# A change to a kernel

A Trainium2 kernel in Tile. Each change is traced through the code before it is run; then its result is given, and at the end why.

## The inputs

From the reference program:

~~~python
D_MODEL = 2048
BATCH = 1
SEQ = 256
DEPTH = 1
HEAD_DIM = 128
MIXER_HEADS = D_MODEL // 256
BRANCH_WIDTH = MIXER_HEADS * HEAD_DIM
N_BRANCHES = 3
FOX_HEADS = MIXER_HEADS
FOX_HEAD_DIM = HEAD_DIM
FOX_W = FOX_HEADS * FOX_HEAD_DIM
Q_BLOCK = 128
MLA_HEADS = MIXER_HEADS
MLA_Q_RANK = D_MODEL // 4
MLA_KV_RANK = D_MODEL // 4
MLA_NOPE_DIM = 128
MLA_ROPE_DIM = 64
MLA_V_DIM = 128
ROPE_THETA = 10000.0
GDN_HEADS = MIXER_HEADS
GDN_HEAD_DIM = HEAD_DIM
GDN_W = GDN_HEADS * GDN_HEAD_DIM
GDN_CONV = 4
GDN_CHUNK = 64
D_FF = 4 * D_MODEL
EPS = 1e-6
IN_SPLIT_SIZES = (FOX_W, FOX_W, FOX_W, FOX_HEADS,
                  MLA_Q_RANK, MLA_KV_RANK, MLA_ROPE_DIM,
                  3 * GDN_W, GDN_W, GDN_HEADS, GDN_HEADS,
                  N_BRANCHES * D_MODEL)
D_IN = sum(IN_SPLIT_SIZES)
kernel_name = 'hybrid_fox_mla_gdn_gated_parallel_block'
_drawn_inputs = setup_inputs
def setup_inputs(seed: int = 0) -> dict:
    key = jax.random.key(seed)
    ks = jax.random.split(key, 20)
    nrm = lambda k, shape, fan_in: jax.random.normal(k, shape, jnp.float32) * (fan_in ** -0.5)
    gain = lambda k, shape: 1.0 + 0.02 * jax.random.normal(k, shape, jnp.float32)
    dt = jnp.exp(jax.random.uniform(ks[10], (DEPTH, GDN_HEADS), jnp.float32,
                                    minval=math.log(1e-3), maxval=math.log(1e-1)))
    return {
        'x': jax.random.normal(ks[0], (BATCH, SEQ, D_MODEL), jnp.float32),
        'attn_norm': gain(ks[1], (DEPTH, D_MODEL)),
        'w_in': nrm(ks[2], (DEPTH, D_MODEL, D_IN), D_MODEL),
        'fox_fgate_bias': 2.0 + 0.5 * jax.random.normal(ks[3], (DEPTH, FOX_HEADS), jnp.float32),
        'mla_q_norm': gain(ks[4], (DEPTH, MLA_Q_RANK)),
        'mla_kv_norm': gain(ks[5], (DEPTH, MLA_KV_RANK)),
        'w_mla_uq': nrm(ks[6], (DEPTH, MLA_Q_RANK, MLA_HEADS, MLA_NOPE_DIM + MLA_ROPE_DIM), MLA_Q_RANK),
        'w_mla_ukv': nrm(ks[7], (DEPTH, MLA_KV_RANK, MLA_HEADS, MLA_NOPE_DIM + MLA_V_DIM), MLA_KV_RANK),
        'gdn_conv': nrm(ks[8], (DEPTH, GDN_CONV, 3 * GDN_W), GDN_CONV),
        'gdn_a_log': jnp.log(jax.random.uniform(ks[9], (DEPTH, GDN_HEADS), jnp.float32, minval=1.0, maxval=16.0)),
        'gdn_dt_bias': dt + jnp.log(-jnp.expm1(-dt)),
        'gdn_out_norm': gain(ks[11], (DEPTH, GDN_HEAD_DIM)),
        'w_branch': nrm(ks[12], (DEPTH, N_BRANCHES, BRANCH_WIDTH, D_MODEL), BRANCH_WIDTH),
        'w_out': nrm(ks[13], (DEPTH, D_MODEL, D_MODEL), D_MODEL),
        'mlp_norm': gain(ks[14], (DEPTH, D_MODEL)),
        'w_up': nrm(ks[15], (DEPTH, D_MODEL, D_FF), D_MODEL),
        'w_down': nrm(ks[16], (DEPTH, D_FF, D_MODEL), D_FF),
        'final_norm': gain(ks[17], (D_MODEL,)),
    }
def setup_inputs(seed=0):
    import zlib
    import numpy as np
    out = dict(_drawn_inputs(seed))
    spreads = {}
    factors = {'attn_norm': 4.028,
     'mla_q_norm': 24.116,
     'mla_kv_norm': 25.509,
     'gdn_out_norm': 21.669,
     'mlp_norm': 12.03,
     'final_norm': 22.374,
     'fox_fgate_bias': 2.991}
    for name, (base, spread) in spreads.items():
        noise = np.random.default_rng([zlib.crc32(name.encode()), seed]).standard_normal(out[name].shape)
        drawn = base * np.exp(spread * noise) if base else spread * noise
        out[name] = __import__('jax').numpy.asarray(drawn.astype(out[name].dtype))
    for name, factor in factors.items():
        out[name] = (out[name] * factor).astype(out[name].dtype)
    return out
~~~

## The kernel

This version passes the check below. Parts that the changes do not touch are left out, as marked.

~~~python
import math
from contextlib import ExitStack, contextmanager
from itertools import chain
import numpy as np
import concourse.bass as bass
import concourse.tile as tile
from concourse import mybir
from concourse._compat import with_exitstack
F32 = mybir.dt.float32
F32R = mybir.dt.float32r
I32 = mybir.dt.int32
AF = mybir.ActivationFunctionType
ALU = mybir.AluOpType
AX = mybir.AxisListType
P = 128
DM = 2048
S = 256
NH = 8
HD = 128
DFF = 8192
EPS = 1e-6
NEG = -1.0e30
C_FQ, C_FK, C_FV, C_FF = 0, 1024, 2048, 3072
C_CQ, C_CKV, C_KPE = 3080, 3592, 4104
C_GQKV, C_GZ, C_GB, C_GA, C_GATE = 4168, 7240, 8264, 8272, 8280
# ... lines 26 to 32 stand in the diff
    j = np.arange(P)
    c[:, K_ID:K_ID + P] = np.eye(P, dtype=np.float32)
    c[:, K_U:K_U + P] = (j[:, None] <= j[None, :])
    c[:, K_MASK + P:K_MASK + 2 * P] = np.where(j[None, :] > j[:, None], np.float32(-NEG), np.float32(0))
    inv = np.float32(10000.0) ** (-np.arange(0, 64, 2, dtype=np.float32) / np.float32(64))
    ang = np.arange(S, dtype=np.float32)[:, None] * inv[None, :].astype(np.float32)
    c[:, K_COS:K_COS + 64] = np.cos(ang).astype(np.float32).reshape(2, P, 32).transpose(1, 0, 2).reshape(P, 64)
    c[:, K_SIN:K_SIN + 64] = np.sin(ang).astype(np.float32).reshape(2, P, 32).transpose(1, 0, 2).reshape(P, 64)
    ti = np.zeros((2, 64, 16, 32), np.float32)
    for h in range(2):
        for k in range(16):
            ti[h, :, k, h * 16 + k] = 1.0
    c[:, K_TI:] = ti.reshape(P, 512)
    return c
@with_exitstack
def decoder_kernel(ctx: ExitStack, tc: tile.TileContext, x, attn_norm, w_in, fox_fgate_bias, mla_q_norm,
# ... lines 49 to 51 left out
    V, A, PE, G = nc.vector, nc.scalar, nc.tensor, nc.gpsimd
    x, out = x[0], out[0]
    w_in, w_uq, w_ukv = w_in[0], w_mla_uq[0], w_mla_ukv[0]
    def pool(name, bufs, space=None):
        if space is None:
            return ctx.enter_context(tc.tile_pool(name=name, bufs=bufs))
        return ctx.enter_context(tc.tile_pool(name=name, bufs=bufs, space=space))
# ... lines 59 to 65 left out
    dp = pool("dp", 1, bass.MemoryType.DRAM)
    cnt = [0]
    def nm(s):
        cnt[0] += 1
        return f"{s}_{cnt[0]}"
    def big(s, dt=F32, tag="m8"):
        return mp.tile([P, 2048], dt, tag=tag, name=nm(s), bufs=13 if tag == "m8" else 1)
    def t2(s="t2", dt=F32):
        return tp.tile([P, 512], dt, tag="t2", name=nm(s), bufs=8)
    def me(s):
        return tp.tile([P, 512], F32, tag="me", name=nm(s), bufs=3)
    def psx(s="px"):
        return px.tile([P, 512], F32, tag="px", name=nm(s))
    def small(shape, s="sm"):
        return sp.tile(shape, F32, tag=nm(s), name=nm(s))
    cst = cp.tile([P, K_W], F32, tag="cst", name="cst")
    nc.sync.dma_start(out=cst[:, 0:P], in_=consts[:, 0:P])
    ident = cst[:, K_ID:K_ID + P]
# ... lines 84 to 88 left out
    xs = [big(f"x{t}") for t in range(2)]
# ... lines 90 to 93 left out
    for src, r, n in ((mlp_norm, 0, 16), (mla_q_norm, 16, 4), (mla_kv_norm, 20, 4)):
        nc.gpsimd.dma_start(out=gv[1][r:r + n, :], in_=src[0].rearrange("(a p) -> a p", p=P))
    gcol = cp.tile([P, 40], F32, tag="gcol", name="gcol")
    warm = psx("warm")
    for _ in range(WARM):
        PE.matmul(warm[:, 0:P], lhsT=ones, rhs=ones, start=True, stop=True)
    def gains(g, c, n):
        p = psx("gv")
        PE.transpose(p[:, 0:n], gv[g], ident[0:n, 0:n])
        V.tensor_copy(out=gcol[:, c:c + n], in_=p[:, 0:n])
    gains(0, 0, 16)
    sel = cp.tile([P, 264], F32R, tag="sel", name="sel")
    def selectors():
        f = t2("sel")
        V.memset(f, 0.0)
        V.memset(f[:, 0:264].rearrange("p (j c) -> p j c", c=33)[:, :, 0:1], 1.0)
        V.tensor_copy(out=sel, in_=f[:, 0:264])
    def transpose_pair(src, ct0, kt0, g0, H, L):
        pv = psx("tr").rearrange("p (a b) -> p a b", a=2)
        for a in range(2):
            for t in range(2):
                PE.transpose(pv[:, a, t * P:(t + 1) * P], src(t, ct0 + a), ident)
        for a in range(2):
            g = gcol[:, g0 + a:g0 + a + 1]
            hh = H(kt0 + a)
            A.activation(out=hh, in_=pv[:, a, :], func=AF.Copy, scale=g)
            V.scalar_tensor_tensor(out=L(kt0 + a), in0=pv[:, a, :], scalar=g, in1=hh.bitcast(F32),
                                   op0=ALU.mult, op1=ALU.subtract)
    def hl_pair(s):
        h = [big(s + "H", F32R).rearrange("p (k t) -> p k t", t=S) for _ in range(2)]
        l = [big(s + "L", F32R).rearrange("p (k t) -> p k t", t=S) for _ in range(2)]
        return (lambda k: h[k // 8][:, k % 8, :]), (lambda k: l[k // 8][:, k % 8, :]), h, l
    uH, uL, _, _ = hl_pair("u")
    def rsqrt_(dst, src, n, s):
# ... lines 128 to 131 left out
        V.tensor_scalar(out=yi.bitcast(I32), in0=src.bitcast(I32), scalar1=1, scalar2=None, op0=ALU.logical_shift_right)
        V.tensor_scalar(out=h, in0=src, scalar1=-0.5, scalar2=None, op0=ALU.mult)
        V.tensor_scalar(out=y.bitcast(I32), in0=yi.bitcast(I32), scalar1=-1, scalar2=0x5F3759DF, op0=ALU.mult, op1=ALU.add)
        for it in range(3):
# ... lines 136 to 140 left out
            V.scalar_tensor_tensor(out=dst if it == 2 else y, in0=t, scalar=1.5, in1=y, op0=ALU.add, op1=ALU.mult)
    ssx = small([P, 2, 4], "ssx")
    def x_prep():
# ... lines 144 to 151 left out
        for t in range(2):
            for q in range(4):
                j = t2("junk")
                A.activation(out=j, in_=xs[t][:, q * 512:(q + 1) * 512], func=AF.Square, accum_out=ssx[:, t, q:q + 1])
# ... lines 156 to 158 left out
    def rstd_of(ss, parts, n, s, r=None):
        m = small([P, 2], s + "m")
        V.tensor_reduce(out=m, in_=ss, axis=AX.X, op=ALU.add)
        V.tensor_scalar(out=m, in0=m, scalar1=1.0 / n, scalar2=EPS, op0=ALU.mult, op1=ALU.add)
        r = small([P, 2], s + "r") if r is None else r
        rsqrt_(r, m, 2, s)
        return r
    rstd = small([P, 2], "rstd")
    CK = 2
    pending = []
    anchor = []
    @contextmanager
    def behind():
        with ExitStack() as st:
            for i in anchor:
                st.enter_context(tc.issue_after(i))
            yield
    def later(steps, f):
        pending.append([steps, f])
# ... lines 178 to 186 stand in the diff
        ks = {}
        order = [(bi, kc) for bi in range(len(blocks)) for kc in range(0, KT, CK)]
        if pair:
            order.sort(key=lambda o: (max(o[0], 1), o[0] < 2 and o[1] >= LATE))
        for bi, kc in order:
            c0, n = blocks[bi]
            if kc == 0:
                ks[bi] = [pm.tile([P, 512], F32, tag="mm", name=nm("mm")) for _ in range(2)]
            ps = ks[bi]
            raw = wp.tile([P, CK, 512], F32, tag="raw", name=nm("raw"), bufs=4)
            r0 = row0 + kc * P
            nc.sync.dma_start(out=raw[:, :, :n], in_=W[r0:r0 + CK * P, c0:c0 + n].rearrange("(k p) n -> p k n", p=P))
            wh = wp.tile([P, CK, 512], F32R, tag="wh", name=nm("wh"), bufs=3)
            wl = wp.tile([P, CK, 512], F32R, tag="wl", name=nm("wl"), bufs=3)
            h = A.copy(out=wh[:, :, :n], in_=raw[:, :, :n])
# ... lines 202 to 211 left out
            if kc + CK == KT:
                for t in range(2):
                    evac(bi, t, ps[t][:, :n])
            yield
    def gemm_first(W, c0, n, evac):
        ps = [[pl.tile([P, 512], F32, tag=tag, name=nm(tag)) for _ in range(2)] for pl, tag in ((pm, "mm"), (px, "px"))]
        for k in range(16):
            raw = wp.tile([P, CK * 512], F32, tag="raw", name=nm("raw"), bufs=4)
            nc.sync.dma_start(out=raw[:, :2 * n], in_=W[k * P:(k + 1) * P, c0:c0 + 2 * n])
            wh = wp.tile([P, CK * 512], F32R, tag="wh", name=nm("wh"), bufs=3)
            wl = wp.tile([P, CK * 512], F32R, tag="wl", name=nm("wl"), bufs=3)
            A.copy(out=wh[:, :2 * n], in_=raw[:, :2 * n])
# ... lines 224 to 233 left out
        for b in range(2):
            for t in range(2):
                evac(b, t, ps[b][t][:, :n])
        yield
    def run(*gens):
        for g in gens:
            for _ in g:
                pass
    def weave(main, side, free=False):
        for _ in main:
            if free:
                next(side, None)
            else:
                with behind():
                    next(side, None)
    def wait(n):
        return range(n)
# ... lines 251 to 255 left out
    def w_cols(blocks, evac):
        return gemm(by_tile(uH), by_tile(uL), w_in, 0, 16, blocks, evac)
    def split_blocks(c0, c1):
# ... lines 259 to 261 left out
        while c0 < c1:
            r.append((c0, min(w, c1 - c0)))
            c0 += w
        return r
    evc = [0]
    def scaled_evac(o, i, t):
        evc[0] += 1
        if evc[0] % 2:
            A.activation(out=o, in_=i, func=AF.Copy, scale=rstd[:, t:t + 1])
        else:
            V.tensor_scalar(out=o, in0=i, scalar1=rstd[:, t:t + 1], scalar2=None, op0=ALU.mult)
    def ev_copy(o, i):
        evc[0] += 1
        if evc[0] % 2:
# ... lines 276 to 281 stand in the diff
    dtb, alog, fbias, onorm = vec[:, 0:8], vec[:, 8:16], vec[:, 16:24], vec[:, 24:24 + HD]
    def load_vectors():
        nc.sync.dma_start(out=cw_r, in_=gdn_conv[0].rearrange("j (c p) -> (j c) p", p=P))
        for src, o, n in ((gdn_dt_bias, 0, 8), (gdn_a_log, 8, 8), (fox_fgate_bias, 16, 8), (gdn_out_norm, 24, HD)):
            nc.sync.dma_start(out=vec[:, o:o + n], in_=src.broadcast_to([P, n]))
        for _ in wait(4):
            yield
        selectors()
        p = psx("cw")
        PE.transpose(p[:, 0:96], cw_r, ident[0:96, 0:96])
        V.tensor_copy(out=cw, in_=p[:, 0:96])
        yield
    def softplus_parts(z, n, s):
        ab = small([P, n], s + "a")
        V.scalar_tensor_tensor(out=ab, in0=z, scalar=-1.0, in1=z, op0=ALU.mult, op1=ALU.max)
        e = small([P, n], s + "e")
        A.activation(out=e, in_=ab, func=AF.Exp, scale=-1.0)
        d = small([P, n], s + "d")
        V.tensor_scalar(out=d, in0=e, scalar1=2.0, scalar2=None, op0=ALU.add)
        V.reciprocal(out=d, in_=d)
        r = small([P, n], s + "r")
        V.tensor_tensor(out=r, in0=e, in1=d, op=ALU.mult)
        r2 = small([P, n], s + "q")
        V.tensor_tensor(out=r2, in0=r, in1=r, op=ALU.mult)
        p = small([P, n], s + "p")
        V.tensor_scalar(out=p, in0=r2, scalar1=2.0 / 17, scalar2=2.0 / 15, op0=ALU.mult, op1=ALU.add)
        for k in (13, 11, 9, 7, 5, 3, 1):
            V.tensor_tensor(out=p, in0=p, in1=r2, op=ALU.mult)
            V.tensor_scalar(out=p, in0=p, scalar1=2.0 / k, scalar2=None, op0=ALU.add)
        V.tensor_tensor(out=p, in0=p, in1=r, op=ALU.mult)
        return p, e
    def bc(ap, n):
        return ap.unsqueeze(2).broadcast_to(list(ap.shape) + [n])
    def attention(logits, bias, vtile, o):
        blk = (slice(0, P), slice(P, 384))
        pp, pT = {}, {}
        def weights(h):
            ps = psx("lg")
            logits(h, ps)
            sl = t2("sl")[:, 0:384]
            p = t2("pp")[:, 0:384]
            st = tp.tile([P, 6], F32, tag="st", name=nm("st"), bufs=6)
            for t, r in enumerate(blk):
                V.tensor_tensor_reduce(out=sl[:, r], in0=ps[:, r], in1=bias(h, t), scale=1.0, scalar=3.0e38,
                                       op0=ALU.add, op1=ALU.min, accum_out=st[:, t:t + 1])
            for t, r in enumerate(blk):
                A.activation(out=p[:, r], in_=sl[:, r], func=AF.Exp, scale=-1.0, bias=st[:, t:t + 1], accum_out=st[:, 2 + t:3 + t])
            V.reciprocal(out=st[:, 4:6], in_=st[:, 2:4])
            for t, r in enumerate(blk):
                V.tensor_scalar(out=p[:, r], in0=p[:, r], scalar1=st[:, 4 + t:5 + t], scalar2=None, op0=ALU.mult)
            pp[h] = p
        def turn(h):
            pt = psx("pT")
            for b in range(3):
                PE.transpose(pt[:, b * P:(b + 1) * P], pp[h][:, b * P:(b + 1) * P], ident)
            pT[h] = t2("pT")[:, 0:384]
            A.copy(out=pT[h], in_=pt[:, 0:384])
        def values(h):
            po = psx("po")
            hs = slice(h * P, (h + 1) * P)
            PE.matmul(po[:, 0:S], lhsT=vtile[:, 0, hs], rhs=pT[h][:, 0:S], start=True, stop=False)
            PE.matmul(po[:, P:S], lhsT=vtile[:, 1, hs], rhs=pT[h][:, S:384], start=False, stop=True)
            A.copy(out=o[:, h, :], in_=po[:, 0:S])
        for i in range(NH + 4):
            if i < NH:
                weights(i)
            if 0 <= i - 2 < NH:
                turn(i - 2)
# ... lines 350 to 353 left out
    def spill(o, s):
        d = dp.tile([P, 2048], F32, tag=s, name=s)
        nc.gpsimd.dma_start(out=d, in_=o.rearrange("p h t -> p (h t)"))
        return d
    lat = big("lat", tag="m8a").rearrange("p (t c) -> p t c", t=2)
    latk = sp.tile([P, 2, 72], F32, tag="latk", name="latk")
    blocks = split_blocks(C_FF, C_GQKV)
    def lat_evac(bi, t, ps):
        c0, n = blocks[bi]
# ... lines 363 to 366 left out
    def latent(off, gain0, s):
        ss = small([P, 2, 1], s + "ss")
        for t in range(2):
            j = t2("junk")
            A.activation(out=j, in_=lat[:, t, off:off + 512], func=AF.Square, accum_out=ss[:, t, :])
        r = rstd_of(ss, 1, 512, s)
        cn = [t2(s + "n") for _ in range(2)]
# ... lines 374 to 376 left out
        HL = big("cHL", F32R).rearrange("p (a k t) -> p a k t", a=2, k=4)
# ... lines 378 to 384 left out
    def load_split(src, n):
        r = []
        for k in range(2):
            raw = wp.tile([P, CK, 512], F32, tag="raw", name=nm("raw"), bufs=4)
            src(raw, k)
            wh = wp.tile([P, CK, 512], F32R, tag="wh", name=nm("wh"), bufs=3)
            wl = wp.tile([P, CK, 512], F32R, tag="wl", name=nm("wl"), bufs=3)
            A.copy(out=wh, in_=raw)
# ... lines 393 to 395 left out
    def by_token(w, H, L, t):
        ps = psx("bt")
# ... lines 398 to 404 left out
    def by_feature(w, H, L, dst, scale):
        for a in range(2):
            ps = psx("bf").rearrange("p (a t) -> p a t", a=2)
# ... lines 408 to 414 left out
            if scale == 1.0:
                ev_copy(dst[:, 2 * a:2 * a + 2, :], ps)
            else:
                A.activation(out=dst[:, 2 * a:2 * a + 2, :], in_=ps, func=AF.Copy, scale=scale)
    def load_heads(w, h0, h1, d0, d1):
        def f(raw, k):
            d = raw.rearrange("p k (h d) -> p k h d", h=h1 - h0)
            for kk in range(2):
                r0 = k * S + kk * P
                nc.sync.dma_start(out=d[:, kk], in_=w[r0:r0 + P, h0:h1, d0:d1])
        return load_split(f, 512)
    def rope(dst, src, t, nh):
        c = cos[:, t, :].unsqueeze(1).broadcast_to([P, nh, 32])
        s = sin[:, t, :].unsqueeze(1).broadcast_to([P, nh, 32])
        a, b = (z.rearrange("p (h j) -> p h j", j=32)[:, 0:nh, :] for z in (lambda q: (q[:, 0:256], q[:, 256:512]))(t2("ro")))
        x1, x2 = src[:, :, 0:32], src[:, :, 32:64]
        V.tensor_tensor(out=a, in0=x1, in1=c, op=ALU.mult)
        V.tensor_tensor(out=b, in0=x2, in1=s, op=ALU.mult)
        V.tensor_tensor(out=dst[:, :, 0:32], in0=a, in1=b, op=ALU.subtract)
        a, b = (z.rearrange("p (h j) -> p h j", j=32)[:, 0:nh, :] for z in (lambda q: (q[:, 0:256], q[:, 256:512]))(t2("ro")))
        V.tensor_tensor(out=a, in0=x2, in1=c, op=ALU.mult)
        V.tensor_tensor(out=b, in0=x1, in1=s, op=ALU.mult)
        V.tensor_tensor(out=dst[:, :, 32:64], in0=a, in1=b, op=ALU.add)
    kpT = sp.tile([P, S], F32, tag="kpT", name="kpT")
    qpT = big("qpT").rearrange("p (h t) -> p h t", t=S)
    G.memset(qpT, 0.0)
    prep = []
    def mla_prep():
        pk = psx("pk")
        for t in range(2):
            kr = tp.tile([P, 2, 64], F32, tag="kr", name=nm("kr"), bufs=2)
            rope(kr[:, 0:1, :], latk[:, t, 8:72].unsqueeze(1), t, 1)
            V.tensor_copy(out=kr[:, 1, :], in_=kr[:, 0, :])
            PE.transpose(pk[:, t * P:(t + 1) * P], kr.rearrange("p a b -> p (a b)"), ident)
        V.tensor_copy(out=kpT, in_=pk[:, 0:S])
# ... lines 450 to 454 left out
    def mla_proj():
        cH, cL = prep[0]
        knT = big("knT", tag="m8b").rearrange("p (h t) -> p h t", t=S)
# ... lines 458 to 460 left out
        vt = big("mv").rearrange("p (t c) -> p t c", t=2)
        for g in range(2):
            w = load_heads(w_ukv, 4 * g, 4 * g + 4, 128, 256)
            for t in range(2):
                ev_copy(vt[:, t, g * 512:(g + 1) * 512], by_token(w, cH, cL, t))
            yield
        cH, cL = prep[1]
        qnT = big("qnT", tag="m8a").rearrange("p (h t) -> p h t", t=S)
# ... lines 469 to 472 left out
        qrs = [t2("qr") for _ in range(2)]
# ... lines 474 to 478 left out
    def mla():
        knT, vt, qnT = mt["knT"], mt["vt"], mt["qnT"]
        yield
        for t in range(2):
            qr = mt["qr"][t]
            pq = psx("pq").rearrange("p (a t) -> p a t", a=4)
            for a in range(4):
                PE.transpose(pq[:, a, :], qr[:, a * P:(a + 1) * P], ident)
            for e in range(2):
                r = slice(64 * e, 64 * e + 64)
                qv = qpT[r].rearrange("p (a e) t -> p e a t", e=2)[:, e]
                A.activation(out=qv[:, :, t * P:(t + 1) * P], in_=pq[r], func=AF.Copy, scale=sc)
        o = big("om").rearrange("p (h t) -> p h t", t=S)
        def logits(h, ps):
            PE.matmul(ps[:, 0:P], lhsT=qnT[:, h, 0:P], rhs=knT[:, h, 0:P], start=True, stop=False)
            PE.matmul(ps[:, 0:P], lhsT=qpT[:, h, 0:P], rhs=kpT[:, 0:P], start=False, stop=True)
            PE.matmul(ps[:, P:384], lhsT=qnT[:, h, P:], rhs=knT[:, h, :], start=True, stop=False)
            PE.matmul(ps[:, P:384], lhsT=qpT[:, h, P:], rhs=kpT, start=False, stop=True)
        yield
        yield from attention(logits, lambda h, t: cst[:, K_MASK + P:K_MASK + S] if t == 0 else cst[:, K_MASK:K_MASK + S], vt, o)
        spilled["mla"] = spill(o, "om_d")
        yield
# ... lines 501 to 522 stand in the diff
        for t in range(2):
            V.scalar_tensor_tensor(out=z[:, t, :], in0=latk[:, t, 0:8], scalar=-1.0, in1=fbias, op0=ALU.mult, op1=ALU.subtract)
        zf = z.rearrange("p t h -> p (t h)")
        lp, _ = softplus_parts(zf, 16, "sf")
        nl = small([P, 16], "nl")
        V.scalar_tensor_tensor(out=nl, in0=zf, scalar=0.0, in1=lp, op0=ALU.max, op1=ALU.add)
        yield
        pc = psx("fc")
        PE.matmul(pc[:, 0:16], lhsT=U, rhs=nl, start=True, stop=False)
        PE.matmul(pc[:, 8:16], lhsT=ones, rhs=nl[:, 0:8], start=False, stop=True)
        yield
        ncum = small([P, 16], "ncum")
        V.tensor_copy(out=ncum, in_=pc[:, 0:16])
        yield
        pr = psx("fr")
        PE.transpose(pr[0:16, 0:P], ncum, ident)
        rT = sp.tile([16, P], F32, tag="frT", name="frT")
        V.tensor_scalar(out=rT, in0=pr[0:16, 0:P], scalar1=-1.0, scalar2=None, op0=ALU.mult)
        fd = dp.tile([8, 2, P], F32, tag="fd", name="fd")
        for t in range(2):
            nc.gpsimd.dma_start(out=fd[:, t, :], in_=rT[8 * t:8 * t + 8, :])
        rows = big("frow")
        nc.gpsimd.dma_start(out=rows, in_=fd.rearrange("h t p -> (h t p)").unsqueeze(0).broadcast_to([P, 2048]))
        fx.update(ncum=ncum, rows=rows.rearrange("p (h s) -> p h s", s=S))
        yield
    def fox():
        ncum, rows = fx["ncum"], fx["rows"]
        o = big("of").rearrange("p (h t) -> p h t", t=S)
        def logits(h, ps):
            PE.matmul(ps[:, 0:P], lhsT=fqT[:, h, 0:P], rhs=fkT[:, h, 0:P], start=True, stop=True)
            PE.matmul(ps[:, P:384], lhsT=fqT[:, h, P:], rhs=fkT[:, h, :], start=True, stop=True)
        def bias(h, t):
            n = P if t == 0 else S
            b = t2("fb")[:, 0:n]
            V.scalar_tensor_tensor(out=b, in0=rows[:, h, 0:n], scalar=ncum[:, t * 8 + h:t * 8 + h + 1],
                                   in1=(cst[:, K_MASK + P:K_MASK + S] if t == 0 else cst[:, K_MASK:K_MASK + S]),
                                   op0=ALU.add, op1=ALU.add)
            return b
        yield
        yield from attention(logits, bias, fv, o)
        spilled["fox"] = spill(o, "of_d")
        yield
    kq = [big("kq").rearrange("p (h w t) -> p h w t", h=4, w=2) for _ in range(2)]
    vtok = big("vtok", tag="m8b").rearrange("p (t c) -> p t c", t=2)
    gx = {}
    def gqkv_evac(bi, t, ps):
        e = me("gq")
        scaled_evac(e, ps, t)
# ... lines 571 to 601 stand in the diff
        def f(bi, t, ps):
            c0, n = blocks[bi]
            z0, z1 = c0 - C_GZ, min(c0 + n, C_GB) - C_GZ
            A.activation(out=zg[:, t, z0:z1], in_=ps[:, 0:z1 - z0], func=AF.Silu, scale=rstd[:, t:t + 1])
            if c0 + n > C_GB:
                V.tensor_scalar(out=gba[:, t, :], in0=ps[:, z1 - z0:n], scalar1=rstd[:, t:t + 1], scalar2=None, op0=ALU.mult)
        return f
    zblocks = split_blocks(C_GZ, C_GATE)
    def gdn():
        V.tensor_tensor(out=zg.rearrange("p t (h d) -> p (t h) d", d=HD), in0=zg.rearrange("p t (h d) -> p (t h) d", d=HD),
                        in1=onorm.unsqueeze(1).broadcast_to([P, 16, HD]), op=ALU.mult)
        z = small([P, 2, 2, 8], "gz")
        V.tensor_tensor(out=z[:, 0], in0=gba[:, :, 8:16], in1=dtb.unsqueeze(1).broadcast_to([P, 2, 8]), op=ALU.add)
        V.tensor_copy(out=z[:, 1], in_=gba[:, :, 0:8])
# ... lines 616 to 618 left out
        V.scalar_tensor_tensor(out=ng, in0=zf[:, 0:16], scalar=0.0, in1=lp[:, 0:16], op0=ALU.max, op1=ALU.add)
        ea = small([P, 8], "ea")
        A.activation(out=ea, in_=alog, func=AF.Exp)
        gl = small([P, 2, 8], "gl")
        V.scalar_tensor_tensor(out=gl, in0=ng.rearrange("p (t h) -> p t h", t=2), scalar=-1.0,
                               in1=ea.unsqueeze(1).broadcast_to([P, 2, 8]), op0=ALU.mult, op1=ALU.mult)
        beta = small([P, 16], "beta")
        V.tensor_scalar(out=beta, in0=zf[:, 16:32], scalar1=0.0, scalar2=None, op0=ALU.min)
        A.activation(out=beta, in_=beta, func=AF.Exp)
        b1 = small([P, 16], "b1")
        V.tensor_scalar(out=b1, in0=e[:, 16:32], scalar1=1.0, scalar2=None, op0=ALU.add)
        V.reciprocal(out=b1, in_=b1)
        V.tensor_tensor(out=beta, in0=beta, in1=b1, op=ALU.mult)
        yield
        glf = gl.rearrange("p t h -> p (t h)")
        pc = psx("pc")
# ... lines 635 to 637 left out
        V.tensor_copy(out=gc, in_=pc[:, 0:24])
        yield
        pr = psx("pr")
        PE.transpose(pr[0:16, 0:P], gc[:, 0:16], ident)
        gcT = sp.tile([16, P], F32, tag="gcT", name="gcT")
        V.tensor_copy(out=gcT, in_=pr[0:16, 0:P])
        gcd = dp.tile([16 * P], F32, tag="gcd", name="gcd")
        nc.gpsimd.dma_start(out=gcd.rearrange("(a b) -> a b", a=16), in_=gcT)
        E = big("E")
        yield
        nc.gpsimd.dma_start(out=E, in_=gcd.unsqueeze(0).broadcast_to([P, 16 * P]))
        Ev = E.rearrange("p (u i) -> p u i", u=16)
        for _ in wait(7):
            yield
        for g in range(0, 16, 4):
            for u in range(g, g + 4):
                V.tensor_scalar(out=Ev[:, u, :], in0=Ev[:, u, :], scalar1=gc[:, u:u + 1], scalar2=0.0, op0=ALU.subtract, op1=ALU.min)
            A.activation(out=Ev[:, g:g + 4, :], in_=Ev[:, g:g + 4, :], func=AF.Exp)
            V.tensor_tensor(out=Ev[:, g:g + 4, :], in0=Ev[:, g:g + 4, :], in1=U.unsqueeze(1).broadcast_to([P, 4, P]), op=ALU.mult)
            yield
        ex = small([P, 16], "ex")
        V.tensor_tensor(out=ex[:, 0:8], in0=gc[:, 16:24], in1=gc[:, 0:8], op=ALU.subtract)
# ... lines 660 to 665 stand in the diff
            for h in range(4):
                j = 4 * g + h
                sq = t2("sq")
                A.activation(out=sq, in_=kq[g][:, h].rearrange("p w t -> p (w t)"), func=AF.Square)
                qh, ql = t2("sqH", F32R), t2("sqL", F32R)
                A.copy(out=qh, in_=sq)
                V.tensor_tensor(out=ql, in0=sq, in1=qh.bitcast(F32), op=ALU.subtract)
                if h % 2:
                    yield
                PE.matmul(pn[0:32, :], lhsT=sel[:, 32 * j:32 * j + 32], rhs=qh, start=(j == 0), stop=False)
                PE.matmul(pn[0:32, :], lhsT=sel[:, 32 * j:32 * j + 32], rhs=ql, start=False, stop=(j == 7))
        yield
        A.copy(out=nT, in_=pn[0:8, :])
        yield
        pc = psx("pnT")
        for a in range(4):
            PE.transpose(pc[:, 8 * a:8 * a + 8], nT[:, a * P:(a + 1) * P], ident[0:8, 0:8])
        nrm = small([P, 32], "nrm")
        V.tensor_scalar(out=nrm, in0=pc[:, 0:32], scalar1=EPS, scalar2=None, op0=ALU.add)
# ... lines 685 to 687 left out
        V.tensor_tensor(out=nk, in0=nrm[:, 0:16], in1=rn[:, 0:16], op=ALU.mult)
        s = small([P, 16], "s")
        V.tensor_tensor(out=s, in0=rn[:, 0:16], in1=rn[:, 0:16], op=ALU.mult)
        V.tensor_tensor(out=s, in0=s, in1=beta, op=ALU.mult)
        ns = small([P, 16], "ns")
        V.tensor_scalar(out=ns, in0=s, scalar1=-1.0, scalar2=None, op0=ALU.mult)
        yield
        XT = Ev
        AT = big("AT").rearrange("p (u i) -> p u i", u=16)
        for t in range(2):
            for g in range(4):
                pg = psx("pg").rearrange("p (h w i) -> p h w i", h=2, w=2)
                for hh in range(2):
                    h = 2 * g + hh
                    kk = kq[h // 4]
# ... lines 703 to 709 left out
        nd = dp.tile([4, 16, 32, 32], F32, tag="nd", name="nd")
        for b in range(4):
            nc.gpsimd.dma_start(out=nd[b].rearrange("u j i -> j u i"), in_=XT[32 * b:32 * b + 32, :, 32 * b:32 * b + 32])
        for _ in wait(3):
            yield
        NT = big("NT", tag="m8a")
# ... lines 716 to 719 left out
        for _ in wait(3):
# ... lines 721 to 724 left out
        tmp = t2("fs").rearrange("p (c j) -> p c j", c=16)
        for i in range(1, 32):
            V.tensor_tensor(out=tmp[:, :, 0:i + 1], in0=T[:, :, 0:i + 1],
                            in1=Nb[:, 0:i + 1, i].unsqueeze(1).broadcast_to([P, 16, i + 1]), op=ALU.mult)
            V.tensor_reduce(out=T[:, :, i], in_=tmp[:, :, 0:i + 1], axis=AX.X, op=ALU.add)
            if i % 2 or i > 12:
                yield
        td = dp.tile([P, 16, 32], F32, tag="td", name="td")
        nc.gpsimd.dma_start(out=td, in_=T)
        DT = big("DT")
        G.memset(DT, 0.0)
        DT = DT.rearrange("p (u i) -> p u i", u=16)
        for _ in wait(2):
# ... lines 738 to 743 left out
        for _ in wait(7):
            yield
        D, OD = (big(z, tag="m8").rearrange("p (u i) -> p u i", u=16) for z in ("D", "OD"))
# ... lines 747 to 750 left out
        def blocks_of(w, k0, m0, lhsT, rhs, dst, s):
            per = 512 // w
            for u0 in range(0, 16, per):
                p = psx(s).rearrange("p (u i) -> p u i", i=w)[m0:m0 + w]
# ... lines 755 to 757 left out
                ev_copy(dst[m0:m0 + w, u0:u0 + n, :], p[:, 0:n, :])
# ... lines 759 to 776 left out
        kS_ = big("kS").rearrange("p (a h d) -> p a h d", a=2, h=8)
        kt0, S1 = kS_[:, 0], kS_[:, 1]
        for g in range(2):
            pt = psx("k0").rearrange("p (h d) -> p h d", h=4)
            for h in range(4):
                PE.transpose(pt[:, h, :], kq[g][:, h, 0, 0:P], ident)
            A.copy(out=kt0[:, 4 * g:4 * g + 4, :], in_=pt)
        R = vtok.rearrange("p t (h d) -> p (t h) d", d=HD)
        V.tensor_tensor(out=R, in0=R, in1=bc(nk, HD), op=ALU.mult)
        yield
        og = R
        def quad(f, s):
            p = psx(s).rearrange("p (u i) -> p u i", u=4)
# ... lines 790 to 792 left out
        def q4(s):
            return t2(s).rearrange("p (u d) -> p u d", u=4)
        for t in range(2):
            qs, vv = {}, {}
            gu = [(g, t * 8 + 4 * g, slice(t * 8 + 4 * g, t * 8 + 4 * g + 4)) for g in range(2)]
            if t == 1:
                for g, u0, u in gu:
                    p = quad(lambda o, k: PE.matmul(o, lhsT=kq[g][:, k, 0, P:], rhs=S1[:, 4 * g + k, :], start=True, stop=True), "kS")
# ... lines 801 to 811 left out
            if t == 0:
                for g, u0, u in gu:
# ... lines 814 to 817 left out
                    A.copy(out=S1[:, 4 * g:4 * g + 4, :], in_=p)
            for g, u0, u in gu:
                if t == 1:
                    p = quad(lambda o, k: PE.matmul(o, lhsT=kq[g][:, k, 1, P:], rhs=S1[:, 4 * g + k, :], start=True, stop=True), "qS")
# ... lines 822 to 824 left out
                if t == 0:
                    ev_copy(og[:, u, :], p)
                else:
                    V.tensor_tensor(out=og[:, u, :], in0=qs, in1=p, op=ALU.add)
# ... lines 829 to 831 left out
        A.activation(out=sq, in_=og, func=AF.Square)
        V.tensor_reduce(out=ms, in_=sq, axis=AX.X, op=ALU.add)
        c = small([P, 16], "c")
        V.tensor_scalar(out=c, in0=rn[:, 16:32], scalar1=HD ** -0.5, scalar2=None, op0=ALU.mult)
        V.tensor_tensor(out=ms, in0=ms, in1=c, op=ALU.mult)
        V.tensor_tensor(out=ms, in0=ms, in1=c, op=ALU.mult)
        V.tensor_scalar(out=ms, in0=ms, scalar1=1.0 / HD, scalar2=EPS, op0=ALU.mult, op1=ALU.add)
# ... lines 839 to 841 left out
        V.tensor_tensor(out=f, in0=f, in1=c, op=ALU.mult)
        V.tensor_tensor(out=og, in0=og, in1=bc(f, HD), op=ALU.mult)
        V.tensor_tensor(out=og, in0=og, in1=zg.rearrange("p t (h d) -> p (t h) d", d=HD), op=ALU.mult)
        yield
        yield
        H = big("ogH", F32R).rearrange("p (h t) -> p h t", t=S)
        L = big("ogL", F32R).rearrange("p (h t) -> p h t", t=S)
        for t in range(2):
            for g in range(2):
                p = quad(lambda o, k: PE.transpose(o, og[:, t * 8 + 4 * g + k, :], ident), "oT")
                hh = H[:, 4 * g:4 * g + 4, t * P:(t + 1) * P]
                A.copy(out=hh, in_=p)
# ... lines 854 to 856 left out
    gd = dp.tile([S, 3 * DM], F32, tag="gd", name="gd")
    def gates(b0, b1):
        def gate_evac(bi, t, ps):
            e = me("ge")
            A.activation(out=e, in_=ps, func=AF.Sigmoid, scale=rstd[:, t:t + 1])
            nc.gpsimd.dma_start(out=gd[t * P:(t + 1) * P, (b0 + bi) * 512:(b0 + bi + 1) * 512], in_=e)
        return w_cols([(C_GATE + i * 512, 512) for i in range(b0, b1)], gate_evac)
    g_cols = [(C_GQKV + i * 512, 512) for i in range(6)]
    fox_cols = [(i * 512, 512) for i in range(6)]
    side = chain(x_prep(), load_vectors())
    next(side)
    weave(gemm_first(w_in, blocks[0][0], blocks[0][1], lat_evac), side, True)
    weave(w_cols(blocks[2:], lambda bi, t, ps: lat_evac(2, t, ps)), side, True)
    side = chain(mla_prep(), fox_decay())
    weave(w_cols(fox_cols[0:1], fox_evac_at(0)), side)
    run(mla_proj())
    side = chain(side, mla())
    weave(w_cols(fox_cols[1:], fox_evac_at(1)), side)
    run(side)
    side = fox()
    weave(w_cols(zblocks, gz_evac_at(zblocks)), side)
    run(side)
    o_gdn = []
    delta = gdn()
    weave(w_cols(g_cols[0:4], lambda bi, t, ps: gqkv_evac(bi, t, ps)), until(delta, "decays"))
    weave(w_cols(g_cols[4:6], lambda bi, t, ps: gqkv_evac(bi + 4, t, ps)), delta)
    def reload(d, s, r):
        H = big(s + "H", F32R).rearrange("p (h t) -> p h t", t=S)
        L = big(s + "L", F32R).rearrange("p (h t) -> p h t", t=S)
        o = big(s)
        r.extend((H, L))
        for q in range(0, 2048, 512):
            nc.sync.dma_start(out=o[:, q:q + 512], in_=d[:, q:q + 512])
            yield
        o = o.rearrange("p (h t) -> p h t", t=S)
        for _ in wait(2):
            yield
        for h in range(0, 8, 2):
            hs = slice(h, h + 2)
            A.copy(out=H[:, hs, :], in_=o[:, hs, :])
# ... lines 897 to 918 stand in the diff
        for t in range(2):
            h, l = (z[n // 2][:, r, t * P:(t + 1) * P].rearrange("p k (g b) -> p k g b", b=32) for z in (H, L))
# ... lines 921 to 945 stand in the diff
            for t in range(2):
                nc.sync.dma_start(out=x2[t][:, n * 512:(n + 1) * 512], in_=x[t * P:(t + 1) * P, n * 512:(n + 1) * 512])
                yield
    hH, hL, hHt, hLt = hl_pair("h")
    ss2 = small([P, 2, 4], "ss2")
    def out_evac(n, t, ps):
        xb = x2[t][:, n * 512:(n + 1) * 512]
        V.tensor_tensor(out=xb, in0=ps, in1=xb, op=ALU.add)
        j = t2("junk")
        A.activation(out=j, in_=xb, func=AF.Square, accum_out=ss2[:, t, n:n + 1])
        if t == 1:
            turned([x2[tt][:, n * 512:(n + 1) * 512] for tt in range(2)], lambda y: gained(y, n))
    def gained(y, n):
        yv = y.rearrange("p (gt k b) -> p k gt b", gt=8, k=4)
        for k in range(4):
            A.activation(out=yv[:, k], in_=yv[:, k], func=AF.Copy, scale=gcol[:, 16 + 4 * n + k:17 + 4 * n + k])
        halves_of(y, n, hHt, hLt)
    weave(gemm(by_tile(mH), by_tile(mL), w_out[0], 0, 16, [(n * 512, 512) for n in range(4)], out_evac, True), load_x2())
    r2 = rstd_of(ss2, 4, DM, "r2")
    r2s = small([P, 2], "r2s")
    V.tensor_tensor(out=r2s, in0=r2, in1=r2, op=ALU.mult)
    fg = big("fg")
# ... lines 968 to 972 left out
    for c in range(4):
        dH, dL, dHt, dLt = hl_pair("d")
        rr = {}
        def up_evac(n, t, ps):
            r = rr[t] = t2("r")
            A.activation(out=r, in_=ps, func=AF.Relu)
            V.tensor_tensor(out=r, in0=r, in1=r, op=ALU.mult)
            if t == 1:
                turned([rr[0], rr[1]], lambda y: halves_of(y, n, dHt, dLt))
        weave(gemm(by_tile(hH), by_tile(hL), w_up[0], 0, 16, [(c * 2048 + n * 512, 512) for n in range(4)], up_evac, c == 0),
              load_fg() if c == 2 else iter(()))
        def down_evac(n, t, ps):
            xb = x2[t][:, n * 512:(n + 1) * 512]
            V.scalar_tensor_tensor(out=xb, in0=ps, scalar=r2s[:, t:t + 1], in1=xb, op0=ALU.mult, op1=ALU.add)
            if c == 3:
                j = t2("junk")
                A.activation(out=j, in_=xb, func=AF.Square, accum_out=ss3[:, t, n:n + 1])
        run(gemm(by_tile(dH), by_tile(dL), w_down[0], c * 2048, 16, [(n * 512, 512) for n in range(4 if c < 3 else 3)], down_evac, True))
    m3 = small([P, 2], "m3")
    V.tensor_reduce(out=m3, in_=ss3[:, :, 0:3], axis=AX.X, op=ALU.add)
    V.tensor_scalar(out=m3, in0=m3, scalar1=1.0 / DM, scalar2=EPS, op0=ALU.mult, op1=ALU.add)
    for t in range(2):
        V.tensor_tensor(out=x2[t][:, 0:1536], in0=x2[t][:, 0:1536], in1=fg[:, 0:1536], op=ALU.mult)
    parts = []
    for q in range(4):
        wh = big("lH", F32R, "m8a" if q == 3 else "m8").rearrange("p (k n) -> p k n", k=4)
        wl = big("lL", F32R, "m8b" if q == 3 else "m8").rearrange("p (k n) -> p k n", k=4)
        for kc in range(0, 4, CK):
            raw = wp.tile([P, CK, 512], F32, tag="raw", name=nm("raw"), bufs=4)
            r0 = 3 * 2048 + (4 * q + kc) * P
            nc.sync.dma_start(out=raw, in_=w_down[0][r0:r0 + CK * P, 1536:].rearrange("(k p) n -> p k n", p=P))
            A.copy(out=wh[:, kc:kc + CK, :], in_=raw)
            V.tensor_tensor(out=wl[:, kc:kc + CK, :], in0=raw, in1=wh[:, kc:kc + CK, :].bitcast(F32), op=ALU.subtract)
        parts.append((wh, wl))
    for t in range(2):
        ps = pm.tile([P, 512], F32, tag="mm", name=nm("mm"))
# ... lines 1009 to 1017 left out
        V.tensor_scalar(out=m, in0=ss3[:, t, 3:4], scalar1=1.0 / DM, scalar2=m3[:, t:t + 1], op0=ALU.mult, op1=ALU.add)
# ... lines 1019 to 1021 left out
        A.activation(out=x2[t][:, 0:512], in_=x2[t][:, 0:512], func=AF.Copy, scale=r)
        nc.scalar.dma_start(out=rows[:, 0:512], in_=x2[t][:, 0:512])
        V.tensor_scalar(out=x2[t][:, 512:1536], in0=x2[t][:, 512:1536], scalar1=r, scalar2=None, op0=ALU.mult)
        nc.sync.dma_start(out=rows[:, 512:1536], in_=x2[t][:, 512:1536])
        V.scalar_tensor_tensor(out=xb, in0=xb, scalar=r, in1=fg[:, 1536:], op0=ALU.mult, op1=ALU.mult)
# ... lines 1027 to 1030 left out
def kernel(**inputs):
# ... lines 1032 to 1040 left out
    args.append(nc.dram_tensor("out_0_dram", (1, S, DM), F32, kind="ExternalOutput").ap())
# ... lines 1042 to 1045 left out
~~~

## The check

Each version is built for the chip and then run in the instruction-level simulator with its race detector on. The run must end, and the outputs must be finite and agree with the reference within bounds. A version can fail by a data race, a semaphore race, a deadlock, NaN or inf, wrong values, a read of memory that it has not written, or a refusal by the build. The simulator fills memory that was never written with NaN and refuses most reads of bytes that still belong to an earlier tile. Tile gives a tile its slot at its first write; tiles of one tag take their slots in the order in which the code first writes them, while other ready work may be reordered; a deadlock over slots is found when the kernel is built.

## Change 1, to the kernel above

~~~diff
--- before.py
+++ after.py
@@ -26,7 +26,7 @@
 K_ID, K_U, K_MASK, K_COS, K_SIN, K_TI = 0, 128, 256, 512, 576, 640
 K_W = K_TI + 512
 WARM = 12
-TURN = 9
+TURN = 8
 LATE = 12
 def shape_constants():
     c = np.zeros((P, K_W), np.float32)
@@ -178,9 +178,11 @@
     def tick():
         for p in pending:
             p[0] -= 1
-        while pending and pending[0][0] <= 0:
+        due = [p for p in pending if p[0] <= 0]
+        pending[:] = [p for p in pending if p[0] > 0]
+        for p in due:
             with behind():
-                pending.pop(0)[1]()
+                p[1]()
     def by_tile(f):
         return lambda k, t: f(k)[:, t * P:(t + 1) * P]
     def gemm(lhsH, lhsL, W, row0, KT, blocks, evac, pair=False):
@@ -276,6 +278,19 @@
             A.copy(out=o, in_=i)
         else:
             V.tensor_copy(out=o, in_=i)
+    def turned(src, *then):
+        zy = big("zy")
+        z, y = zy[:, 0:1024], zy[:, 1024:2048]
+        zv = z.rearrange("p (j t k b) -> p t k j b", j=4, t=2, k=4)
+        for t in range(2):
+            V.transpose(out=zv[:, t], in_=src[t].rearrange("p (k j b) -> p k j b", k=4, j=4))
+        d = dp.tile([P, 1024], F32, tag="turn", name=nm("turn"), bufs=4)
+        nc.gpsimd.dma_start(out=d, in_=z)
+        dv = d.rearrange("(g a) (j x) -> j a g x", a=32, j=4)
+        for j in range(4):
+            nc.gpsimd.dma_start(out=y[32 * j:32 * j + 32].rearrange("a (g x) -> a g x", g=4), in_=dv[j])
+        for i, f in enumerate(then):
+            later(TURN + i, lambda f=f: f(y))
     cw_r = cp.tile([96, P], F32, tag="cw_r", name="cw_r")
     cw = cp.tile([P, 96], F32, tag="cw", name="cw")
     vec = cp.tile([P, 24 + HD], F32, tag="vec", name="vec")
@@ -501,22 +516,22 @@
     fqT = big("fqT").rearrange("p (h t) -> p h t", t=S)
     fkT = big("fkT").rearrange("p (h t) -> p h t", t=S)
     fv = big("fv").rearrange("p (t c) -> p t c", t=2)
+    fe = {}
     def fox_evac_at(b0):
         return lambda bi, t, ps: fox_evac(bi + b0, t, ps)
     def fox_evac(bi, t, ps):
         if bi >= 4:
             scaled_evac(fv[:, t, (bi - 4) * 512:(bi - 3) * 512], ps, t)
             return
-        e = me("fe")
+        e = fe[t] = me("fe")
         scaled_evac(e, ps, t)
-        pt = psx("ft").rearrange("p (a t) -> p a t", a=4)
-        for a in range(4):
-            PE.transpose(pt[:, a, :], e[:, a * P:(a + 1) * P], ident)
+        if t == 1:
+            turned([fe[0], fe[1]], *[lambda y, t=t: fox_heads(bi, y, t) for t in range(2)])
+    def fox_heads(bi, y, t):
         h0 = (bi % 2) * 4
-        if bi < 2:
-            A.activation(out=fqT[:, h0:h0 + 4, t * P:(t + 1) * P], in_=pt, func=AF.Copy, scale=-(HD ** -0.5))
-        else:
-            ev_copy(fkT[:, h0:h0 + 4, t * P:(t + 1) * P], pt)
+        d = (fqT if bi < 2 else fkT)[:, h0:h0 + 4, t * P:(t + 1) * P].rearrange("p k (g b) -> p k g b", b=32)
+        yt = y.rearrange("p (g t k b) -> p t k g b", g=4, t=2, k=4)[:, t]
+        A.activation(out=d, in_=yt, func=AF.Copy, scale=-(HD ** -0.5) if bi < 2 else 1.0)
     fx = {}
     def fox_decay():
         z = small([P, 2, 8], "fz")
@@ -571,31 +586,36 @@
         gx[t] = e
         if t == 0:
             return
-        for a in range(2):
-            pt = psx("cv").rearrange("p (a b) -> p a b", a=2)
-            y = t2("y").rearrange("p (a b) -> p a b", a=2)
-            for b in range(2):
-                c = 2 * a + b
-                for tt in range(2):
-                    PE.transpose(pt[:, b, tt * P:(tt + 1) * P], gx[tt][:, c * P:(c + 1) * P], ident)
-                ct = bi * 4 + c
-                A.activation(out=y[:, b, :], in_=pt[:, b, :], func=AF.Copy, scale=cw[:, 72 + ct:73 + ct])
-                for d in range(1, 4):
-                    V.scalar_tensor_tensor(out=y[:, b, d:], in0=pt[:, b, 0:S - d],
-                                           scalar=cw[:, (3 - d) * 24 + ct:(3 - d) * 24 + ct + 1],
-                                           in1=y[:, b, d:], op0=ALU.mult, op1=ALU.add)
-            ct = bi * 4 + 2 * a
-            if ct < 16:
-                h = ct % 8
-                A.activation(out=kq[h // 4][:, h % 4:h % 4 + 2, 1 - ct // 8, :], in_=y, func=AF.Silu)
-            else:
-                h = ct - 16
-                A.activation(out=y, in_=y, func=AF.Silu)
-                pb = psx("vb").rearrange("p (t b d) -> p t b d", t=2, b=2)
-                for tt in range(2):
-                    for b in range(2):
-                        PE.transpose(pb[:, tt, b, :], y[:, b, tt * P:(tt + 1) * P], ident)
-                ev_copy(vtok[:, :, h * P:(h + 2) * P], pb.rearrange("p t b d -> p t (b d)"))
+        turned([gx[0], gx[1]], lambda y: by_channel(y, bi), lambda y: conv(y, bi, 0), lambda y: conv(y, bi, 1))
+    chans = {}
+    def by_channel(y, bi):
+        u = chans[bi] = big("ch")[:, 0:1024].rearrange("p (k t) -> p k t", k=4)
+        yv = y.rearrange("p (g t k b) -> p t k g b", g=4, t=2, k=4)
+        for t in range(2):
+            ev_copy(u[:, :, t * P:(t + 1) * P].rearrange("p k (g b) -> p k g b", b=32), yv[:, t])
+    def conv(_, bi, a):
+        u = chans[bi]
+        y = t2("y").rearrange("p (a b) -> p a b", a=2)
+        for b in range(2):
+            c = 2 * a + b
+            ct = bi * 4 + c
+            A.activation(out=y[:, b, :], in_=u[:, c, :], func=AF.Copy, scale=cw[:, 72 + ct:73 + ct])
+            for d in range(1, 4):
+                V.scalar_tensor_tensor(out=y[:, b, d:], in0=u[:, c, 0:S - d],
+                                       scalar=cw[:, (3 - d) * 24 + ct:(3 - d) * 24 + ct + 1],
+                                       in1=y[:, b, d:], op0=ALU.mult, op1=ALU.add)
+        ct = bi * 4 + 2 * a
+        if ct < 16:
+            h = ct % 8
+            A.activation(out=kq[h // 4][:, h % 4:h % 4 + 2, 1 - ct // 8, :], in_=y, func=AF.Silu)
+        else:
+            h = ct - 16
+            A.activation(out=y, in_=y, func=AF.Silu)
+            pb = psx("vb").rearrange("p (t b d) -> p t b d", t=2, b=2)
+            for tt in range(2):
+                for b in range(2):
+                    PE.transpose(pb[:, tt, b, :], y[:, b, tt * P:(tt + 1) * P], ident)
+            ev_copy(vtok[:, :, h * P:(h + 2) * P], pb.rearrange("p t b d -> p t (b d)"))
     zg = big("zg").rearrange("p (t c) -> p t c", t=2)
     gba = small([P, 2, 16], "gba")
     def gz_evac_at(blocks):
@@ -660,6 +680,8 @@
         V.tensor_copy(out=ex[:, 8:16], in_=gc[:, 8:16])
         A.activation(out=ex, in_=ex, func=AF.Exp)
         yield "decays"
+        for _ in wait(11):
+            yield
         nT = sp.tile([8, 512], F32, tag="nT", name="nT")
         pn = psx("pn")
         for g in range(2):
@@ -897,22 +919,19 @@
             V.tensor_tensor(out=L[:, hs, :], in0=o[:, hs, :], in1=H[:, hs, :].bitcast(F32), op=ALU.subtract)
             if h % 4:
                 yield
+    def idle(n):
+        for _ in wait(n):
+            yield
+    def both(*gens):
+        gens = list(gens)
+        while gens:
+            gens = [g for g in gens if next(g, gens) is not gens]
+            yield
     o_b = [[], [], o_gdn]
     again = [reload(spilled["fox"], "of", o_b[0]), reload(spilled["mla"], "om", o_b[1])]
-    weave(gates(0, 12), chain(delta, *again))
-    run(delta)
-    def turned(src, then):
-        zy = big("zy")
-        z, y = zy[:, 0:1024], zy[:, 1024:2048]
-        zv = z.rearrange("p (j t k b) -> p t k j b", j=4, t=2, k=4)
-        for t in range(2):
-            V.transpose(out=zv[:, t], in_=src[t].rearrange("p (k j b) -> p k j b", k=4, j=4))
-        d = dp.tile([P, 1024], F32, tag="turn", name=nm("turn"), bufs=4)
-        nc.gpsimd.dma_start(out=d, in_=z)
-        dv = d.rearrange("(g a) (j x) -> j a g x", a=32, j=4)
-        for j in range(4):
-            nc.gpsimd.dma_start(out=y[32 * j:32 * j + 32].rearrange("a (g x) -> a g x", g=4), in_=dv[j])
-        later(TURN, lambda: then(y))
+    mixers = both(delta, chain(idle(80), *again))
+    weave(gates(0, 12), mixers)
+    run(again[0])
     def halves_of(y, n, H, L):
         r = slice((n % 2) * 4, (n % 2) * 4 + 4)
         yv = y.rearrange("p (g t k b) -> p t k g b", g=4, t=2, k=4)
@@ -921,25 +940,28 @@
             A.copy(out=h, in_=yv[:, t])
             V.tensor_tensor(out=l, in0=yv[:, t], in1=h.bitcast(F32), op=ALU.subtract)
     mH, mL, mHt, mLt = hl_pair("m")
-    for n in range(4):
-        acc = [t2("acc") for _ in range(2)]
-        for i, b in enumerate((2, 0, 1)):
+    acc = [big("acc") for _ in range(2)]
+    for b in range(3):
+        if b == 1:
+            run(again[1])
+        if b == 2:
+            run(mixers)
+        for n in range(4):
             gt = [t2("gate") for _ in range(2)]
             for t in range(2):
                 nc.gpsimd.dma_start(out=gt[t], in_=gd[t * P:(t + 1) * P, b * DM + n * 512:b * DM + (n + 1) * 512])
-            def evac(bi, t, ps, n=n, acc=acc, i=i, gt=gt):
+            def evac(bi, t, ps, b=b, n=n, gt=gt):
                 g = gt[t]
-                if i == 0:
-                    V.tensor_tensor(out=acc[t], in0=ps, in1=g, op=ALU.mult)
+                a = acc[t][:, n * 512:(n + 1) * 512]
+                if b == 0:
+                    V.tensor_tensor(out=a, in0=ps, in1=g, op=ALU.mult)
                 else:
                     V.tensor_tensor(out=g, in0=ps, in1=g, op=ALU.mult)
-                    V.tensor_tensor(out=acc[t], in0=acc[t], in1=g, op=ALU.add)
-                if i == 2 and t == 1:
-                    turned(acc, lambda y: halves_of(y, n, mHt, mLt))
-            if n == 0 and b < 2:
-                run(again[b])
+                    V.tensor_tensor(out=a, in0=a, in1=g, op=ALU.add)
+                if b == 2 and t == 1:
+                    turned([acc[tt][:, n * 512:(n + 1) * 512] for tt in range(2)], lambda y: halves_of(y, n, mHt, mLt))
             weave(gemm(by_tile(lambda k, b=b: o_b[b][0][:, k, :]), by_tile(lambda k, b=b: o_b[b][1][:, k, :]), w_branch[0, b], 0, 8,
-                       [(n * 512, 512)], evac), chain(*again))
+                       [(n * 512, 512)], evac), mixers)
     x2 = [big(f"xx{t}") for t in range(2)]
     def load_x2():
         for n in range(4):
~~~

### Trace

1. The hunks in order.
 a. `TURN` 9 to 8.
 b. `tick` takes every due entry, not only the head of `pending`.
 c. `turned` moves up and takes several callbacks, delayed `TURN + i`; it uses tag `m8` (`zy`, 13 slots) and DRAM tag `turn` (4).
 d. `fox_evac` drops its PE transposes for `turned` plus `fox_heads`.
 e. `gqkv_evac` goes to `turned` plus `by_channel` (new `m8` tile `ch`) and two `conv` calls.
 f. `gdn` waits 11 extra yields after `"decays"`.
 g. `idle`, `both` and `mixers`; the reloads run beside `delta`.
 h. The branch loop has `b` outside; `acc` becomes two `m8` tiles.

2. `tick`. Each entry is decremented, due ones are collected in list order, and the rest stay. Entries of delay 8, 9 and 10 from one `turned` come due on successive ticks, so `by_channel` precedes `conv` 0, which precedes `conv` 1. The callbacks never call `later`, so nothing is lost by `pending[:] =`. `lambda f=f: f(y)` binds `f`; `y` and `bi` are locals of their own call. The call to `tick` itself is in left-out lines; the only gap inside `gemm` is between `h = A.copy(...)` and `if kc + CK == KT`, so it runs once per step, ahead of the evac.

3. Layout of `turned` for the new callers. The source column is `k*128 + j*32 + b`. After the 32x32 transposes, `z` partition `32g + a` holds feature `a` of the block for tokens of group g. The DRAM trip puts it at `y[32j + a]`, columns `(g t k b)`. So partition is the feature within head k, and the token is `t*128 + g*32 + b`. `fox_heads` reads `"p (g t k b) -> p t k g b"` and writes `"p k (g b) -> p k g b"`: [128,4,4,32] both sides, head `h0 + k`. The old scale `-(HD ** -0.5)` for `bi < 2` and 1.0 for keys is kept. `by_channel` has the same pattern into `[P,4,256]`; `u[:, c, :]` is channel tile `bi*4 + c`, as the old `pt[:, b, :]` was. VectorE's transpose being 32x32 blocks in SBUF, as the Trainium skill's VectorE page states, matches this use. Values agree.

4. Are `fqT` and `fkT` written before `fox` reads them? `fox_cols[1:]` is five blocks of 8 steps. Block 3 ends at step 24; `fox_heads` run at ticks 32 and 33 of 40. `fox()` starts in the next weave. Block 0's entries are due at steps 8 and 9 of this weave. Closed by the two `fv` blocks that give 16 more ticks.

5. Is `kq` written before `gdn` reads it? `delta` reaches `"decays"` after about 15 yields of the 32 steps, and `until` is meant to stop there. Block 3 ends on step 32; its `conv` 1 is due at tick 10 of the second weave. `delta` uses steps 1 to 11 for the wait and on step 12 squares `kq[0][:, 0]`. In each step main goes first, so tick 10 is emitted before. The margin is two steps. `vtok` from block 5 comes at tick 10 of `gates`; `delta` reaches `R` only after the 25 yields of the substitution loop. Closed.

6. `m8` slots in the fox phase. At step 24 of `fox_cols[1:]`: u 4, `frow`, `fqT`, `fkT`, and two `zy` (the old one still has t=1 to come at step 25) make 9. At step 32: u 4, `frow`, `fqT`, `fkT`, `fv`, one `zy`: 9. In the gqkv phase: u 4, `zg`, `E`, two `kq`, at most two `zy` and two `ch`: 12. All are within 13.

7. `me` has 3 slots: `fe[0]`, `fe[1]` or the `gx` pair are last read by `V.transpose` inside the same evac, so nothing holds them over later steps. Each `turn` tile is finished by its four read-backs. Closed.

8. `both`: `next(g, gens) is not gens` uses the old list as sentinel until the assignment, so an exhausted generator is dropped and a yielded None or string is kept. `run(again[0])` names a generator that also sits in the chain; by then the chain has met its end and moved on. `run(again[1])` is the same, and `run(mixers)` finishes `delta` before `b == 2` reads `o_gdn`. `o_b[b][0]` is looked up at matmul time. Closed.

9. Slots with the reloads beside `delta`. `idle(80)` ends at step 80 of 96. `of` is loaded in steps 81 to 84 and split in 87 and 88; `om` is loaded in 89 to 92 and split in 95 and 96. At that time u holds 4. If `delta` is still in its chunk loop it holds `zg`, two `kq`, `AT`, an inverse and `kS`, about 6; how many of `DT`, `D`, `OD` survive is in left-out lines. Then `of`, `ofH`, `ofL` reach 13, and after `of` dies `om` takes 13, so `omH` must wait. Is that a cycle? The waiting write needs u to be released. u's last readers are the `gates` matmuls, which need `raw`, `wh`, `wl`, `me` and `gd`, none in `m8`. `behind` only puts side work after the main anchor, never main after side. So u's four slots come free without the waiting tile: a stall, not a cycle. After that: `delta` 6, `ofH`, `ofL`, `omH`, `omL`, and `acc` 2 make 12, and `ogH`, `ogL` come when `kq`, `AT` and `kS` are finished. The printed lines show no cycle, though the hidden tiles keep this the least certain count.

10. `t2` in the branch loop: two `gate` tiles live across four steps, now beside `delta` if it is unfinished. `acc` left this tag, which frees two of eight. No printed line holds six others across a yield. Nothing shown overflows.

11. Branch products: `w_branch[0, b]`, `gd` columns `b * DM` and `o_b[b]` share b; `b == 0` writes `acc` for each n before `b == 1` adds. Sum unchanged.

12. Does `w_out` read `mH` too early? With `b == 2` each n takes 4 steps. n=2's `halves_of` is due after four ticks in n=3 and four in `w_out`, so in step 4 (kc=6). Step 5 reads kc=8, the first of n=2. With 9 it would have fallen in step 5 itself; `TURN = 8` closes it. n=3 is due at tick 8, and `LATE` puts kc=12 at step 13. n=1 is due in the last branch step. `zy` lives up to three here: m 4, og 2, `acc` 2, `zy` 3 make 11.

13. The later `h` and `d` uses get one tick less delay, which only moves writes ahead of reads. The DMA round trip in `turned` is Tile-tracked by tile accesses, so the shorter delay does not change data order.

14. Weighing. No wrong index, early read or certain slot cycle was found. The riskiest new accesses are `halves_of` for n=2, closed by the eight-tick count in step 12, and the `m8` pressure late in `gates`, closed by u being released independently of it. A slot deadlock from the left-out `gdn` tiles is the remaining possibility. The forecast is a pass.

Verdict before the run: it passes the check (chance of passing: 70 in 100).

### Result

The version passed the check.

## Why change 1 passed

A near version read memory that it had not written, or went out of bounds:

~~~text
RuntimeError: Attempt to read data for sbuf tensor kq_18_127 (id: 30) accessed memory that's potentially conflicting with
  - fkT_16_125 (line 72, id: 28)
~~~

From that version to this one (the hunks that bear on the fault; 2 others are left out):

~~~diff
--- before.py
+++ after.py
@@ -27,5 +27,5 @@
 K_W = K_TI + 512
 WARM = 12
-TURN = 9
+TURN = 8
 LATE = 12
 def shape_constants():
@@ -681,4 +681,6 @@
         A.activation(out=ex, in_=ex, func=AF.Exp)
         yield "decays"
+        for _ in wait(11):
+            yield
         nT = sp.tile([8, 512], F32, tag="nT", name="nT")
         pn = psx("pn")
~~~

The easiest place to break is `gdn` reading `kq` after `"decays"`. Delayed `conv` calls now write `kq`, while `A.activation(out=sq, in_=kq[g][:, h]...` reads both halves of a head. Tile can make a read wait only for writes of that tile which the code has already issued, so a read issued before its write can meet the slot's earlier tile. The refusal of such a read is in the check, and the message shows one.

In the near version TURN was 9 and there was no wait. Block 2, which writes the `w=0` half of `kq[0]`, evacuates at step 24, so its first `conv` (delay 10) falls on step 2 of the next weave. `delta` squares `kq[0]` heads 0 and 1 on step 1. The message names `kq_18_127` over `fkT_16_125`, which by the order of `big` calls is likely `kq[0]` in the old slot of `fkT`.

Now `for _ in wait(11):` moves the first square to step 12. The `kq[0]` writes are issued by step 2 and the `kq[1]` writes by step 10, and `kq[1]` is first read on step 14. TURN = 8 alone would order `kq[0]`, but `kq[1]` would be read on step 3, before its step 9 write (not run). The stop of `until` and the `tick` call are left out; the counts assume one tick per step, before the evac.

On a chip. No chip run of this version is shown, and a pass in the simulator leaves that open.

The trace in hindsight. Step 5 decided it, and its finding holds. Its "The margin is two steps" is false: it sets the `kq[1]` write at step 10 against the `kq[0]` read at step 12. Recounted, `kq[0]` is last written on step 2 and read from step 12 (ten), and `kq[1]` is written by step 10 and read from step 14 (four). Step 14 ranked `halves_of` and slot pressure as riskiest, but the near run broke at `kq`. Steps 2 and 5 rest on left-out lines (`tick`'s call, `until`), as does step 9's count of `gdn` tiles. The pass settles step 9's doubt: the build found no slot cycle.

To carry over. When writes move into callbacks delayed by a fixed number of steps, count, for each tile and each half of it, the step that issues the last write and the step of the consumer generator's first read. Include the steps carried over from the preceding weave.
